# A change to a kernel

A Trainium2 kernel in raw Bass. Each change is traced through the code before it is run; then its result is given, and at the end why.

## The inputs

From the reference program:

~~~python
D_MODEL = 1024
BATCH = 1
SEQ = 256
DEPTH = 2
DEC_BATCH = 8
DEC_SEQ = 1
PAST_LEN = 1024
PAGE_SIZE = 128
N_A_LAYERS = DEPTH // 2
N_B_LAYERS = DEPTH - N_A_LAYERS
D_PLE = 256
D_FF = 2816
EPS = 1e-6
SSM_EXPAND = 2
D_INNER = SSM_EXPAND * D_MODEL
SSM_HEAD_DIM = 64
SSM_HEADS = D_INNER // SSM_HEAD_DIM
SSM_GROUPS = 8
HEADS_PER_GROUP = SSM_HEADS // SSM_GROUPS
D_STATE = 128
CONV_W = 4
CONV_DIM = D_INNER + 2 * SSM_GROUPS * D_STATE
SSD_CHUNK = 128
ATT_HEAD_DIM = 64
ATT_HEADS = D_MODEL // ATT_HEAD_DIM
ATT_KV_HEADS = 4
ATT_GROUP = ATT_HEADS // ATT_KV_HEADS
WINDOW = 128
Q_BLOCK = 128
ROPE_THETA = 10000.0
kernel_name = "yoco_mamba2_swa_sink_macaron_decoder_step"
F32 = jnp.float32
~~~

The reference program's inputs, by name, type and shape:

~~~text
x_prompt: float32 [1, 256, 1024]
x_sample: float32 [8, 1, 1024]
state_ssm: float32 [1, 8, 32, 64, 128]
state_conv: float32 [1, 8, 3, 4096]
cache_k: float32 [8, 128, 4, 64]
cache_v: float32 [8, 128, 4, 64]
p_prompt: float32 [2, 1, 256, 256]
p_sample: float32 [2, 8, 1, 256]
ffn1_norm: float32 [2, 1024]
ffn1_wi: float32 [2, 1024, 5632]
ffn1_wo: float32 [2, 2816, 1024]
mix_norm: float32 [2, 1024]
ffn2_norm: float32 [2, 1024]
ffn2_wi: float32 [2, 1024, 5632]
ffn2_wo: float32 [2, 2816, 1024]
ple_norm: float32 [2, 1024]
ple_gate: float32 [2, 1024, 1024]
ple_proj: float32 [2, 256, 1024]
ssm_in: float32 [1, 1024, 6176]
ssm_conv_w: float32 [1, 4, 4096]
ssm_conv_b: float32 [1, 4096]
ssm_dt_bias: float32 [1, 32]
ssm_a_log: float32 [1, 32]
ssm_d: float32 [1, 32]
ssm_norm: float32 [1, 2048]
ssm_out: float32 [1, 2048, 1024]
kv_norm: float32 [1024]
w_kv: float32 [1024, 512]
k_norm: float32 [64]
w_q: float32 [1, 1024, 1024]
q_norm: float32 [1, 64]
attn_sinks: float32 [1, 16]
w_o: float32 [1, 1024, 1024]
~~~

## The kernel

This version passes the check below. Parts that the changes do not touch are left out, as marked.

~~~python
from contextlib import ExitStack
import numpy as np
import concourse.bass as bass
from concourse import mybir
F32 = mybir.dt.float32
F32R = mybir.dt.float32r
ACT = mybir.ActivationFunctionType
ALU = mybir.AluOpType
AX = mybir.AxisListType
P = 128
D = 1024
KT = D // P
T = 256
SEQS = 8
N = T + SEQS
FT = 2816 // P
EPS = 1e-6
HEADS = 32
XT = 16
G = 8
CT = 32
WINDOW = 128
AH = 16
RING = 4
UNIT = KT * P
SCALE = 64 ** -0.5
STAGES = [("f1i0", 2 * FT), ("f1o0", FT), ("sin", 49), ("sout", XT), ("f2i0", 2 * FT), ("pp0", 2), ("f2o0", FT), ("pg0", 8),
          ("f1i1", 2 * FT), ("kv", 4), ("f1o1", FT), ("q", 8), ("o", 8), ("f2i1", 2 * FT), ("pp1", 2), ("f2o1", FT), ("pg1", 8)]
NU = sum(n for _, n in STAGES)
U0 = {}
for _name, _n in STAGES:
    U0[_name] = sum(n for _, n in STAGES[:len(U0)])
A0, _a = {}, 0
for _name, _n in STAGES:
    A0[_name] = _a
    if not (_name[:3] in ("f1o", "f2o") or _name in ("sout", "o")):
        _a += 4 * _n if _name[:2] == "pp" else _n
A0["end"] = _a
BSTAGE = {"f1o0": 0, "sout": 1, "f2o0": 2, "f1o1": 3, "o": 4, "f2o1": 5}
NORM = {"f1i0": 0, "sin": 1, "f2i0": 2, "pg0": 3, "f1i1": 4, "q": 5, "f2i1": 6, "pg1": 7}
POOLED = ["f1i0", "sin", "pg0", "f1i1", "q", "f2i1", "pg1"]
XREADY = {"f1i0": 0, "sin": 8, "f2i0": 16, "pg0": 24, "f1i1": 32, "q": 40, "f2i1": 48, "pg1": 56}
HREADY = {"f1o0": 0, "sout": FT, "f2o0": FT + XT, "f1o1": 2 * FT + XT, "o": 3 * FT + XT, "f2o1": 3 * FT + XT + 8}
HEAD_TILES, HEAD_BATCH = 10, 5
C_ID, C_TRI, C_ONE, C_BLK, C_ROT, C_COS, C_SIN, C_MASK = 0, 128, 256, 384, 512, 640, 640 + N, 640 + 2 * N
C_IND, C_SEL = C_MASK + 384, C_MASK + 388
C_EPS = C_SEL + G
C_WIN = C_EPS + 1
NC_ = C_WIN + 38
G_F1, G_MIX, G_F2, G_PLE, G_KV = 0, 16, 32, 48, 64
V_CW, V_CB, V_D, V_NG, V_ALOG, V_DTB, V_KN, V_QN, V_SINKD, V_SINK = 72, 200, 232, 248, 264, 265, 266, 267, 268, 269
NV = 269 + AH
DT_STEPS = 18
CHUNK0 = 3
H0_AT = 2
NORM_AT = [11, 12, 13, 14, 16, 17, 19, 21]
ROOT_AFTER = {1: (0, 2), 3: (2, 4), 5: (4, 6), 6: (6, 7), 7: (7, 8)}
APPLY_AT = [13, 14, 15, 16, 18, 19, 20, 21]
Z_AT = list(range(12)) + [15, 16, 17, 18]
SILU_AT = {9: (0, 8), 16: (8, 12), 19: (12, 16)}
SLOTS = NORM_AT[-1] + 1
def unit(base, i, j):
    return base + j + 4 * i, (base + j) // RING + i, (base + j) % RING
def trunk_kernel(nc, weights, xT, pT, cst, vec, convst, ssm0, kcT, vc_in, ck, cv,
                 y_out, ssm_p, conv_p, kv_p, ssm_s, conv_s, k_old, v_old, kv_new):
    dtx_rows = nc.dram_tensor("dtx_rows", (SEQS, XT * P), F32, kind="Internal").ap()
    with ExitStack() as ctx:
        def sb(name, shape, dt=F32):
            return ctx.enter_context(nc.sbuf_tensor(name, shape, dt))
        def sem(name):
            return ctx.enter_context(nc.semaphore(name))
        raw = sb("raw", [P, RING, UNIT])
        whi = sb("whi", [P, RING, UNIT], F32R)
        wlo = sb("wlo", [P, RING, UNIT], F32R)
        x = sb("x", [P, KT, N])
        xh = sb("xh", [P, KT, N], F32R)
        xl = sb("xl", [P, KT, N], F32R)
        sq = sb("sq", [P, KT * N])
        with nc.sbuf_tensor("h0", [P, 4, XT * P], F32) as h0buf_:
            h0buf = [h0buf_[:, b, :] for b in range(4)]
        hh = sb("hh", [P, FT, N], F32R)
        hl = sb("hl", [P, FT, N], F32R)
        xact = sb("xact", [P, CT, N])
        with nc.sbuf_tensor("xh2", [P, KT, N], F32R) as xh2, nc.sbuf_tensor("xl2", [P, KT, N], F32R) as xl2:
            pass
        zs = sb("zs", [P, XT, N])
        ph = sb("ph", [P, 2, N], F32R)
        pl = sb("pl", [P, 2, N], F32R)
        gu = sb("gu", [P, 4, N])
        rstd = sb("rstd", [P, N])
        cs = sb("cs", [P, NC_])
        vs = sb("vs", [P, NV])
        avec = sb("avec", [P, 1])
        gsq = sb("gsq", [P, 2, N])
        small = sb("small", [P, 1024])
        bank = [ctx.enter_context(nc.psum_tensor(f"bank{b}", [P, 512], F32)) for b in range(8)]
        ident, tri, ones = cs[:, C_ID:C_ID + P], cs[:, C_TRI:C_TRI + P], cs[:, C_ONE:C_ONE + P]
        eps = cs[:, C_EPS:C_EPS + 1]
        blk, rot = cs[:, C_BLK:C_BLK + P], cs[:, C_ROT:C_ROT + P]
        cosT, sinT, mask = cs[:, C_COS:C_COS + N], cs[:, C_SIN:C_SIN + N], cs[:, C_MASK:C_MASK + 384]
        sq3 = sq[:, :].rearrange("p (k n) -> p k n", k=KT)
        raw_landed = [sem(f"raw_landed{s}") for s in range(RING)]
        hi_ready = sem("hi_ready")
        lo_ready = sem("lo_ready")
        unit_used = sem("unit_used")
        a_free = sem("a_free")
        b_done = sem("b_done")
        b_free = sem("b_free")
        xh_ready = sem("xh_ready")
        xl_ready = sem("xl_ready")
        sq_ready = sem("sq_ready")
        sq_pair = sem("sq_pair")
        sums_done = sem("sums_done")
        std_ready = sem("std_ready")
        silu_done = sem("silu_done")
        h_ready = sem("h_ready")
        hh_ready = sem("hh_ready")
        hl_ready = sem("hl_ready")
        w_init = sem("w_init")
        init = sem("init")
        p_landed = sem("p_landed")
        ph_ready = sem("ph_ready")
        pl_ready = sem("pl_ready")
        pj_done = sem("pj_done")
        sig_done = sem("sig_done")
        dve_step = sem("dve_step")
        act_step = sem("act_step")
        pool_step = sem("pool_step")
        stored = sem("stored")
        x_final = sem("x_final")
        conv_raw = sem("conv_raw")
        conv_first = sem("conv_first")
        conv_sum = sem("conv_sum")
        conv_act = sem("conv_act")
        dt_d_step = sem("dt_d_step")
        dt_a_step = sem("dt_a_step")
        dec_sum = sem("dec_sum")
        dec_act = sem("dec_act")
        pre_p = sem("pre_p")
        pre_d = sem("pre_d")
        pre_a = sem("pre_a")
        dtx_tr = sem("dtx_tr")
        dtx_row = sem("dtx_row")
        dtx_out = sem("dtx_out")
        h0_landed = [sem(f"h0_landed{b}") for b in range(4)]
        h0_used = sem("h0_used")
        y_dec = sem("y_dec")
        ssd_in = sem("ssd_in")
        ssd_diff = sem("ssd_diff")
        ssd_sel = sem("ssd_sel")
        ssd_read = sem("ssd_read")
        ssd_exp = sem("ssd_exp")
        ssd_mm = sem("ssd_mm")
        ssd_part = sem("ssd_part")
        ssd_carry = sem("ssd_carry")
        ssd_isc = sem("ssd_isc")
        ssd_tr = sem("ssd_tr")
        ssd_y = sem("ssd_y")
        tok_ready = sem("tok_ready")
        z_silu = sem("z_silu")
        gated = sem("gated")
        gated_sq = sem("gated_sq")
        gated_sum = sem("gated_sum")
        gated_var = sem("gated_var")
        gated_std = sem("gated_std")
        gn_ready = sem("gn_ready")
        st_out = [sem("st_out0"), sem("st_out1")]
        conv_out = sem("conv_out")
        late_in = [sem("late_in0"), sem("late_in1")]
        late_out = sem("late_out")
        kvh_ready = sem("kvh_ready")
        kvl_ready = sem("kvl_ready")
        head_sq = sem("head_sq")
        head_sum = sem("head_sum")
        head_std = sem("head_std")
        head_inv = sem("head_inv")
        head_bc = sem("head_bc")
        head_n = sem("head_n")
        rot_done = sem("rot_done")
        roped = sem("roped")
        v_tr = sem("v_tr")
        v_tok = sem("v_tok")
        cache_in = sem("cache_in")
        old_out = sem("old_out")
        kv_out = sem("kv_out")
        dec_p = sem("dec_p")
        dec_d = sem("dec_d")
        dec_a = sem("dec_a")
        dec_a_go = sem("dec_a_go")
        s_done = sem("s_done")
        s_masked = sem("s_masked")
        s_max = sem("s_max")
        s_exp = sem("s_exp")
        s_prob = sem("s_prob")
        p_tr = sem("p_tr")
        p_read = sem("p_read")
        dec_o = sem("dec_o")
        dec_l = sem("dec_l")
        pv_done = sem("pv_done")
        block = ctx.enter_context(nc.Block())
        dd = small[0:64, 0:N]
        o_ = N
        dtT = [small[:, o_ + 32 * c:o_ + 32 * c + 32] for c in range(2)]
        o_ += 64
        da4 = [small[:, o_ + P * c:o_ + P * c + P] for c in range(2)]
        tok = sb("tok", [P, 2, 3, HEADS])
        da_bc = sb("da_bc", [P, SEQS, HEADS])
        da_d = sb("da_d", [P, XT, SEQS])
        dt_d = sb("dt_d", [P, XT, SEQS])
        dtx_d = sb("dtx_d", [P, XT, SEQS])
        bc_d = sb("bc_d", [P, G, SEQS])
        b_d = sb("b_d", [P, G, SEQS])
        c_d = sb("c_d", [P, G, SEQS])
        t1d = sb("t1d", [P, XT, SEQS])
        state = sb("state", [P, 2, 256])
        decraw = sb("decraw", [P, CT, SEQS])
        tail = sb("tail", [P, CT, 3])
        zf = zs[:, :, :].rearrange("p k n -> p (k n)")
        convs = zf[:, 8 * N:8 * N + 768].rearrange("p (k w s) -> p k w s", k=CT, w=3)
# ... lines 220 to 250 left out
        nsink = small[:, 30:30 + AH]
# ... lines 252 to 279 left out
        def _(pe):
# ... lines 281 to 329 left out
            def head_spread(n_):
# ... lines 331 to 335 left out
                for b in range(2):
                    mm = pe.matmul(bank[6 + n_ % 2][64 * b:64 * b + 64, 0:N], ident[0:20, 2 * n_ + b:2 * n_ + b + 1].to_broadcast([20, 64]),
# ... lines 338 to 366 left out
            def decode_step(e):
# ... lines 368 to 370 left out
                elif e == 5:
                    pe.wait_ge(dec_d, 2)
                    pe.transpose(bank[0][:, 128:256], sTd, ident)
                    pe.matmul(bank[0][0:64, 256:257], prod[0:64, 0:64], ones[0:64, 0:1], start=True, stop=True)
                    pe.matmul(bank[1][64:128, 256:257], prod[64:128, 0:64], ones[64:128, 0:1], start=True, stop=True).then_inc(dec_p, 1)
                elif e == 8:
                    pe.wait_ge(dec_d, 3)
                    pe.transpose(bank[0][:, 128:256], dP[:, 0:128], ident)
# ... lines 379 to 430 left out
            def chunk_in(k):
# ... lines 432 to 436 left out
                pe.transpose(bank[4][:, 128:256], xact[:, 16 + g, r], ident)
                pe.transpose(bank[4][:, 256:384], xact[:, 2 * g, r], ident)
                pe.transpose(bank[4][:, 384:512], xact[:, 2 * g + 1, r], ident).then_inc(ssd_in, 1)
# ... lines 440 to 462 left out
            def add_inter(g):
                pe.wait_ge(ssd_isc, g + 1)
                for n_ in range(2):
                    mm = pe.matmul(bank[6 + g % 2][:, 256 * n_ + 128:256 * n_ + 256], isc[:, 128 * n_:128 * n_ + 128], ident,
# ... lines 467 to 489 left out
            pe.transpose(bank[4][:, 0:64], dd[:, 0:128], ident[0:64, 0:64])
            pe.transpose(bank[4][:, 64:128], dd[:, 128:256], ident[0:64, 0:64]).then_inc(pre_p, 1)
# ... lines 492 to 506 left out
            for s_ in range(2, SLOTS):
# ... lines 508 to 518 left out
                    norm_sums(NORM_AT.index(s_))
                if s_ == SLOTS - 2:
                    pe.wait_ge(ssd_y, G)
                    for j in range(XT):
                        mm = pe.transpose(bank[3 + j // 4][0:SEQS, 128 * (j % 4):128 * (j % 4) + 128], dtx_d[:, j, :], ident)
                    mm.then_inc(dtx_tr, 1)
            pe.wait_ge(gated_var, G)
            pe.wait_ge(dtx_row, 1)
            stage_b("sout", XT, "f2i0")
            ffn_in("f2i0", 1)
            embed("pp0", 0)
            stage_b("f2o0", FT, "pg0")
            first_units_p("pg0", 2)
            ffn_in("f1i1", None, rh=xh2, rl=xl2)
            for j in range(4):
                unit_a("kv", 0, j, kv_wait=(j == 0))
            stage_b("f1o1", FT, "q")
            for t in range(HEAD_TILES + 6):
                if t < KT:
                    unit_a("q", 0, t, 3 if t < 4 else None, x_wait=(t == 0))
                if t == 0:
                    pe.wait_ge(b_free, 8 * 4)
                    for c in range(2):
                        for n_ in range(2):
                            mm = pe.transpose(bank[7][:, 256 * c + 128 * n_:256 * c + 128 * n_ + 128], vf[:, n_, 128 * c:128 * c + 128], ident)
                    mm.then_inc(v_tr, 1)
                if t == 1:
                    sums("q", 3)
                if t < HEAD_TILES:
                    head_sum_(t)
                if 0 <= t - 5 < HEAD_TILES:
                    head_spread(t - 5)
                if 0 <= t - 6:
                    head_rot(t - 6, kf[:, t - 6, :] if t < 8 else qf[:, t - 8, :])
                if t in (12, 13, 14):
                    for q in range(3 * (t - 12), min(3 * (t - 11), SEQS)):
                        decode_scores(q, 0)
            def scores(e):
                t, b = e // 2, e % 2
                hs = slice(64 * b, 64 * b + 64)
                if e == 0:
                    pe.wait_ge(roped, HEAD_TILES)
                if e >= 2:
                    pe.wait_ge(s_masked, e - 1)
                k = kf[hs, t // 4, :]
                pe.matmul(bank[4 + b][:, 0:128], qf[hs, t, 0:128], k[:, 0:128], start=True, stop=True)
                pe.matmul(bank[4 + b][:, 128:384], qf[hs, t, 128:256], k[:, 0:256], start=True, stop=True).then_inc(s_done, 1)
            def transposes(e):
                pe.wait_ge(s_prob, e + 1)
                if e >= 2:
                    pe.wait_ge(p_read, e - 1)
                for n_ in range(3):
                    mm = pe.transpose(bank[6 + e % 2][:, 128 * n_:128 * n_ + 128], sm[e % 3][:, 128 * n_:128 * n_ + 128], ident)
                mm.then_inc(p_tr, 1)
            def weighted_sum(e):
                t, b = e // 2, e % 2
                pe.wait_ge(p_read, e + 1)
                if t >= 2 and b == 0:
                    pe.wait_ge(hl_ready, HREADY["o"] + t - 1)
                ob = bank[2 + t % 2][64 * b:64 * b + 64, :]
                v_ = slice(64 * (2 * (t // 4) + b), 64 * (2 * (t // 4) + b) + 64)
                pe.matmul(ob[:, 0:128], vtok[:, 0, v_], pT_[e % 2][:, 0:128], start=True, stop=True)
                pe.matmul(ob[:, 128:256], vtok[:, 0, v_], pT_[e % 2][:, 128:256], start=True, stop=False)
                pe.matmul(ob[:, 128:256], vtok[:, 1, v_], pT_[e % 2][:, 256:384], start=False, stop=True).then_inc(pv_done, 1)
            scores(0)
            scores(1)
            pe.wait_ge(v_tok, 1)
            for e in range(AH + 3):
                if 0 <= e - 2 < AH:
# ... lines 588 to 593 stand in the diff
            pe.wait_ge(dec_l, 1)
            stage_b("o", 8, "f2i1")
            ffn_in("f2i1", 4)
            embed("pp1", 1)
            stage_b("f2o1", FT, "pg1")
            first_units_p("pg1", 5)
        @block.scalar
        def _(act):
            steps = [0]
            def round_unit(u, q, s):
                act.wait_ge(raw_landed[s], q * 16 + 16)
                act.wait_ge(unit_used, u + 1)
                act.activation(whi[:, s, :], raw[:, s, :], ACT.Copy).then_inc(hi_ready, 1)
            def ahead(stage, i, j):
                if U0[stage] + RING + j < NU:
                    round_unit(*unit(U0[stage] + RING, i, j))
            def ahead_all(stage, n):
                n -= 2
                if n >= 8:
                    with act.Fori(0, n // RING) as i:
                        for j in range(RING):
                            ahead(stage, i, j)
                for j in range(n // RING * RING if n >= 8 else 0, n):
                    ahead(stage, 0, j)
            def high_x(m, gain, xh=xh):
                act.activation(xh[:, m, :], x[:, m, :], ACT.Copy, scale=vs[:, gain + m:gain + m + 1]).then_inc(xh_ready, 1)
            def square_x(m):
                act.activation(sq3[:, m, :], x[:, m, :], ACT.Square).then_inc(sq_ready, 1)
            def split_tile(m, gain, xh=xh):
                high_x(m, gain, xh)
                square_x(m)
            def split_x(gain, b_stage, stage=None, n=0):
                for m in range(KT):
                    if b_stage is not None:
                        act.wait_ge(b_free, 8 * b_stage + m + 1)
                    split_tile(m, gain)
                for j in range(max(n - 2, 0), n):
                    ahead(stage, 0, j)
            def root(stage):
                act.wait_ge(sums_done, NORM[stage] + 1)
                act.activation(rstd[:, :], bank[4][:, 0:N], ACT.Sqrt, scale=1.0 / D, bias=eps).then_inc(std_ready, 1)
            def ffn_in(stage, out, ffn, aside=None):
                def silu(i, p):
                    act.wait_ge(a_free, A0[stage] + 4 * i + 2 * p + 1 + 4)
                    act.activation(gu[:, 2 * p, :], gu[:, 2 * p, :], ACT.Silu).then_inc(silu_done, 1)
                def round_h(i, p):
                    act.wait_ge(h_ready, FT * ffn + 2 * i + p + 1)
                    dst = hh[:, p, :] if isinstance(i, int) else hh[:, bass.ds(2 * i + p, 1), :].rearrange("p a n -> p (a n)")
                    act.activation(dst, gu[:, 2 * p + 1, :], ACT.Copy).then_inc(hh_ready, 1)
                ahead(stage, 0, 0)
                ahead(stage, 0, 1)
                if stage in NORM:
                    root(stage)
                act.preload_act_table(ACT.Silu)
                silu(0, 0)
                ahead(stage, 0, 2)
                round_h(0, 0)
                silu(0, 1)
                ahead(stage, 0, 3)
                round_h(0, 1)
                if aside:
                    aside()
                with act.Fori(1, 2 * FT // RING) as i:
                    ahead(stage, i, 0)
                    silu(i, 0)
                    ahead(stage, i, 1)
                    round_h(i, 0)
                    ahead(stage, i, 2)
                    silu(i, 1)
# ... lines 663 to 753 left out
            for s_ in range(2, SLOTS):
# ... lines 755 to 779 left out
                if s_ in APPLY_AT:
                    g = APPLY_AT.index(s_)
# ... lines 782 to 816 left out
            for e in range(AH + 4):
                if 0 <= e - 3 < AH:
# ... lines 819 to 825 left out
                if e < AH:
# ... lines 827 to 848 left out
        def _(dve):
# ... lines 850 to 868 left out
            def add_b(stage, n, scale, gain, after):
                b = BSTAGE[stage]
                for m in range(KT):
# ... lines 872 to 875 left out
                    dve.scalar_tensor_tensor(out=x[:, m, :], in0=bank[m][:, 0:N], scalar=scale, in1=x[:, m, :],
                                             op0=ALU.mult, op1=ALU.add).then_inc(b_free, 1)
# ... lines 878 to 940 left out
            def gates(gate, layer, gain):
                def gated_add(j):
# ... lines 943 to 945 left out
                    dve.tensor_tensor(x[:, j, :], x[:, j, :], t_, ALU.add).then_inc(x_final, 1)
# ... lines 947 to 970 left out
            def rope(n_, tile):
# ... lines 972 to 974 left out
                dve.tensor_tensor(tile, tile, aw[:, 2, :], ALU.add).then_inc(roped, 1)
# ... lines 976 to 996 left out
            dt_step(dve.tensor_scalar(t_, t_, vs[0:64, V_DTB:V_DTB + 1], None, ALU.add))
# ... lines 998 to 1000 left out
            dt_step(dve.tensor_scalar(r_, e_, 2.0, None, ALU.add))
# ... lines 1002 to 1005 left out
            for k in (15, 13, 11, 9, 7, 5, 3):
                dt_step(dve.scalar_tensor_tensor(out=a_, in0=a_, scalar=1.0 / k, in1=s2_, op0=ALU.add, op1=ALU.mult))
            dt_step(dve.scalar_tensor_tensor(out=a_, in0=a_, scalar=1.0, in1=s_, op0=ALU.add, op1=ALU.mult))
            dt_step(dve.scalar_tensor_tensor(out=a_, in0=a_, scalar=2.0, in1=m_, op0=ALU.mult, op1=ALU.add))
# ... lines 1010 to 1022 left out
            def conv_taps(i, p):
# ... lines 1024 to 1030 left out
                for k in range(3):
# ... lines 1032 to 1034 left out
                    dve.scalar_tensor_tensor(out=out, in0=xr[:, k:k + T], scalar=w, in1=out, op0=ALU.mult, op1=ALU.add).then_inc(conv_sum, 1)
# ... lines 1036 to 1046 left out
            for c in range(2):
                dve.tensor_copy(dtT[c], bank[4][:, 64 * c + 32:64 * c + 64])
                ins = dve.tensor_copy(da4[c].rearrange("p (k h) -> p k h", k=4), bank[4][:, 64 * c:64 * c + 32].unsqueeze(1).to_broadcast([P, 4, HEADS]))
            ins.then_inc(pre_d, 1)
            for k in (0, 32):
                ins = dve.tensor_tensor(dgl[k:k + 32], ident[k:k + 32, k:k + 32].unsqueeze(1).to_broadcast([32, SEQS, HEADS]),
                                        dd[k:k + 32, T:N].unsqueeze(2).to_broadcast([32, SEQS, HEADS]), ALU.mult)
            ins.then_inc(pre_d, 1)
            cw_ = lambda k: vs[:, V_CW + CT * k:V_CW + CT * k + CT].unsqueeze(2).to_broadcast([P, CT, SEQS])
            link(dve, dve_step, steps, dve.tensor_tensor(csum, decraw[:, :, :], cw_(3), ALU.mult))
            link(dve, dve_step, steps, dve.tensor_tensor(csum, csum, vs[:, V_CB:V_CB + CT].unsqueeze(2).to_broadcast([P, CT, SEQS]), ALU.add))
            for k in range(3):
                link(dve, dve_step, steps, dve.tensor_tensor(cwork, convs[:, :, k, :], cw_(k), ALU.mult))
                ins = dve.tensor_tensor(csum, csum, cwork, ALU.add)
                if k < 2:
                    link(dve, dve_step, steps, ins)
            ins.then_inc(dec_sum, 1)
            def z_take(s_):
                if s_ == 8:
                    dve.wait_ge(conv_out, 48)
                if s_ in Z_AT:
                    t = Z_AT.index(s_)
                    take(zs[:, t, :], "sin", 33 + t, banks=2)
            z_take(0)
            ahead("sin", 0, 33)
            dve.wait_ge(dec_act, 1)
            dve.tensor_copy(b_d[:, :, :], xact[:, 16:24, T:N])
            link(dve, dve_step, steps, dve.tensor_copy(c_d[:, :, :], xact[:, 24:32, T:N]))
            dve.tensor_tensor(bc_d[:, :, :], b_d[:, :, :], c_d[:, :, :], ALU.mult).then_inc(pre_d, 1)
            dve.wait_ge(pre_p, 2)
            cum_ps = bank[5][:, 0:128].rearrange("p (c k h) -> p c k h", c=2, k=2)
            dve.tensor_copy(tok[:, :, 0, :], cum_ps[:, :, 0, :])
            link(dve, dve_step, steps, dve.tensor_copy(tok[:, :, 2, :], cum_ps[:, :, 1, :]))
            dve.tensor_tensor(tok[:, :, 1, :], tok[:, :, 2, :], tok[:, :, 0, :], ALU.subtract).then_inc(pre_d, 1)
            dve.tensor_copy(ident_r, ident)
            dve.tensor_scalar(mask_r, tri, -1.0, 1e30, ALU.add, ALU.mult)
            dve.wait_ge(pre_a, 1)
            for k in (32, 96):
                ins = dve.tensor_tensor(cum4[k:k + 32], bank[2][k:k + 32, 0:256], cum4[k:k + 32].bitcast(F32), ALU.subtract)
            link(dve, dve_step, steps, ins)
            for c in range(2):
                R = diffR[c].rearrange("p (k l) -> p k l", k=4)
                ind = lambda n0, n1: cs[n0:n1, C_IND:C_IND + 4].unsqueeze(2).to_broadcast([n1 - n0, 4, P])
                cum_ = cum4[:, P * c:P * c + P].bitcast(F32)
                dve.tensor_tensor(R[0:64], cum_[0:64].unsqueeze(1).to_broadcast([64, 4, P]), ind(0, 64), ALU.mult)
                dve.tensor_copy(R[64:128], ind(64, 128))
                dve.tensor_copy(diffL[c][0:64], ones[0:64])
                ins = dve.tensor_scalar(diffL[c][64:128], cum_[64:128], -1.0, None, ALU.mult)
            ins.then_inc(pre_d, 1)
            z_take(1)
            ahead("sin", 0, 34)
            dve.wait_ge(pre_a, 2)
            dve.tensor_tensor(tok[:, :, 1, :], tok[:, :, 1, :], small[:, N:N + 64].rearrange("p (c h) -> p c h", c=2), ALU.mult).then_inc(tok_ready, 1)
            dve.wait_ge(pre_p, 3)
            for b in range(2):
                hs = slice(64 * b, 64 * b + 64)
                spread = lambda ps: ps[hs, 0:256].rearrange("p (s k b) -> p b k s", s=SEQS, b=2)[:, b]
                dve.tensor_copy(da_d[hs, :, :], spread(bank[6]))
                ins = dve.tensor_copy(dt_d[hs, :, :], spread(bank[7]))
            link(dve, dve_step, steps, ins)
            dve.tensor_tensor(dtx_d[:, :, :], xact[:, 0:16, T:N], dt_d[:, :, :], ALU.mult)
            dve.tensor_copy(bc_d[:, :, :], bank[3][:, 0:64])
            dve.tensor_copy(da_bc[:, :, :], bank[6][:, 0:256]).then_inc(pre_d, 1)
            def decode_y():
                dve.wait_ge(h0_used, 8)
                dve.wait_ge(pre_a, 3)
                link(dve, dve_step, steps, dve.tensor_tensor(t1d[:, :, :], bank[2][:, 0:128].rearrange("p (k s) -> p k s", k=XT), da_d[:, :, :], ALU.mult))
                link(dve, dve_step, steps, dve.tensor_tensor(dt_d[:, :, :].rearrange("p (g t) s -> p g t s", g=G), bc_d[:, :, :].unsqueeze(2).to_broadcast([P, G, 2, SEQS]),
                                                             dtx_d[:, :, :].rearrange("p (g t) s -> p g t s", g=G), ALU.mult))
                link(dve, dve_step, steps, dve.tensor_tensor(t1d[:, :, :], t1d[:, :, :], dt_d[:, :, :], ALU.add))
                xd = xact[:, 0:XT, T:N]
                link(dve, dve_step, steps, dve.tensor_tensor(xd, xd, vs[:, V_D:V_D + XT].unsqueeze(2).to_broadcast([P, XT, SEQS]), ALU.mult))
                dve.tensor_tensor(xd, xd, t1d[:, :, :], ALU.add).then_inc(y_dec, 1)
            def by_head(a):
                return a.rearrange("p (h w) -> p h w", h=4)
            def heads(a):
                return a.unsqueeze(2).to_broadcast([P, 4, 64])
            def chunk_in(k):
                g, c = k // 2, k % 2
                dve.wait_ge(ssd_in, k + 1)
                if k == 0:
                    dve.wait_ge(tok_ready, 1)
                if k >= 2:
                    dve.wait_ge(ssd_part, k - 1)
                dve.tensor_copy(cbb[k % 2], bank[4][:, 0:256])
                dve.tensor_tensor(by_head(xdt[k % 2]), by_head(bank[4][:, 256:512]), heads(dtT[c][:, 4 * g:4 * g + 4]), ALU.mult)
                dve.tensor_tensor(by_head(xte[k % 2]), by_head(bank[4][:, 256:512]), heads(tok[:, c, 1, 4 * g:4 * g + 4]), ALU.mult).then_inc(ssd_read, 1)
            def carry(k):
                g, c = k // 2, k % 2
                dve.wait_ge(ssd_part, k + 1)
                if c == 0:
                    dve.tensor_copy(h1, bank[3][:, 0:256]).then_inc(ssd_carry, 1)
                    return
                if g > 0:
                    dve.wait_ge(ssd_tr, g)
                dve.tensor_tensor(by_head(isc), by_head(bank[3][:, 256:512]), heads(tok[:, 1, 0, 4 * g:4 * g + 4]), ALU.mult).then_inc(ssd_isc, 1)
                link(dve, dve_step, steps, dve.tensor_tensor(by_head(h1), by_head(h1), heads(tok[:, 1, 2, 4 * g:4 * g + 4]), ALU.mult))
                if g >= 2:
                    dve.wait_ge(st_out[g % 2], 16 * (g // 2))
                dve.tensor_tensor(state[:, g % 2, :], h1, bank[3][:, 0:256], ALU.add).then_inc(ssd_carry, 1)
            def decay(k):
                dve.wait_ge(ssd_exp, k + 1)
                dve.wait_ge(ssd_read, k + 1)
                dve.tensor_tensor(by_head(Dm[k % 2]), by_head(Dm[k % 2]), cbb[k % 2][:, 0:128].unsqueeze(1).to_broadcast([P, 4, P]), ALU.mult).then_inc(ssd_mm, 1)
            def finish(g):
                dve.wait_ge(ssd_tr, g + 1)
                for n_ in range(2):
                    xt_ = xact[:, 2 * g + n_, 0:T]
                    ins = dve.scalar_tensor_tensor(out=xt_, in0=xt_, scalar=vs[:, V_D + 2 * g + n_:V_D + 2 * g + n_ + 1],
                                                   in1=bank[6 + g % 2][:, 256 * n_:256 * n_ + 256], op0=ALU.mult, op1=ALU.add)
                ins.then_inc(ssd_y, 1)
            def low_z(t):
                dve.wait_ge(hh_ready, HREADY["sout"] + t + 1)
                dve.tensor_tensor(hl[:, t, :], zs[:, t, :], hh[:, t, :].bitcast(F32), ALU.subtract).then_inc(hl_ready, 1)
            for s_ in range(2, SLOTS):
                z_take(s_)
                if s_ == H0_AT + SEQS:
                    decode_y()
                if s_ in NORM_AT:
                    g = NORM_AT.index(s_)
                    dve.wait_ge(z_silu, 1 + (g > 3) + (g > 5))
                    dve.wait_ge(ssd_y, g + 1)
                    dve.tensor_tensor(zs[:, 2 * g:2 * g + 2, :], zs[:, 2 * g:2 * g + 2, :], xact[:, 2 * g:2 * g + 2, :], ALU.mult).then_inc(gated, 1)
                k = s_ - CHUNK0
                if 0 <= k < 2 * G:
                    chunk_in(k)
                if 0 <= k - 3 < 2 * G and k % 2 == 1:
                    finish((k - 3) // 2)
                if 0 <= k < 2 * G:
                    decay(k)
                if 0 <= k - 1 < 2 * G:
                    carry(k - 1)
                if s_ in Z_AT:
                    ahead("sin", 0, 33 + Z_AT.index(s_))
                if s_ in APPLY_AT:
                    g = APPLY_AT.index(s_)
                    dve.wait_ge(gated_std, [g >= g0 for g0, _ in ROOT_AFTER.values()].count(True))
                    link(dve, dve_step, steps, dve.reciprocal(xact[:, 2 * g, :], xact[:, 2 * g, :]))
                    for t in (2 * g, 2 * g + 1):
                        dve.scalar_tensor_tensor(out=zs[:, t, :], in0=zs[:, t, :], scalar=vs[:, V_NG + t:V_NG + t + 1],
                                                 in1=xact[:, 2 * g, :], op0=ALU.mult, op1=ALU.mult).then_inc(gn_ready, 1)
                    low_z(2 * g)
                    low_z(2 * g + 1)
                if s_ == SLOTS - 2:
                    dve.wait_ge(dtx_tr, 1)
# ... lines 1192 to 1204 left out
                ahead("kv", 0, j)
            ahead_all("f1o1", FT)
            add_b("f1o1", FT, 0.5, G_MIX + 8, "q")
            for t in range(HEAD_TILES + 6):
                if t == 1:
                    row_factor("q")
                    take(qf[:, 0, :], "q", 0)
                    take(qf[:, 1, :], "q", 1)
                    dve.wait_ge(v_tr, 1)
                    dve.tensor_copy(vtok, bank[7][:, :].rearrange("p (c n) -> p c n", c=2)).then_inc(v_tok, 1)
                if 2 <= t < KT:
                    take(qf[:, t, :], "q", t)
                if 0 <= t - 5 < HEAD_TILES:
                    head_norm(t - 5, kf[:, t - 5, :] if t < 7 else qf[:, t - 7, :], V_KN if t < 7 else V_QN)
                if 0 <= t - 6:
                    rope(t - 6, kf[:, t - 6, :] if t < 8 else qf[:, t - 8, :])
                if t < KT:
                    ahead("q", 0, t)
                if t == HEAD_BATCH - 1:
                    head_inverse(0)
                if t == HEAD_TILES - 1:
                    head_inverse(1)
            def decode_step(n_):
                dve.wait_ge(dec_p, n_)
                if n_ == 1:
                    dve.tensor_copy(sTd[:, 0:64], bank[0][:, 0:64])
                    dve.tensor_copy(sTd[:, 64:128], bank[1][:, 0:64]).then_inc(dec_d, 1)
                    dve.tensor_tensor(prod.rearrange("p (a b) -> p a b", a=2)[:, 0, :].rearrange("p (s k i) -> p s k i", s=SEQS, k=2),
                                      qf[:, :, T:N].rearrange("p (k i) s -> p s k i", k=2),
                                      kf[:, :, T:N].rearrange("p k s -> p s k").unsqueeze(3).to_broadcast([P, SEQS, 2, 4]), ALU.mult).then_inc(dec_d, 1)
                elif n_ == 2:
                    dve.tensor_scalar(dS[:, 0:128], bank[0][:, 128:256], SCALE, None, ALU.mult)
                    dve.tensor_scalar(dS[0:64, 128:129], bank[0][0:64, 256:257], SCALE, None, ALU.mult)
                    link(dve, dve_step, steps, dve.tensor_scalar(dS[64:128, 128:129], bank[1][64:128, 256:257], SCALE, None, ALU.mult))
                    link(dve, dve_step, steps, dve.tensor_reduce(dm[:, 0:1], dS, AX.X, ALU.max))
                    link(dve, dve_step, steps, dve.tensor_scalar(dm[:, 0:1], dm[:, 0:1], vs[:, V_SINKD:V_SINKD + 1], None, ALU.max))
                    dve.tensor_scalar(dm[:, 1:2], dm[:, 0:1], -1.0, None, ALU.mult).then_inc(dec_a_go, 1)
                elif n_ == 3:
                    dve.tensor_copy(pTd, bank[0][:, 128:256]).then_inc(dec_d, 1)
                else:
                    for b in range(2):
                        hs = slice(64 * b, 64 * b + 64)
                        od3 = od[hs, :].rearrange("p (s k i) -> p s k i", s=SEQS, k=2)
                        link(dve, dve_step, steps, dve.tensor_tensor(od3, bank[1][hs, 128 + 64 * b:192 + 64 * b].rearrange("p (s k i) -> p s k i", s=SEQS, k=2),
                                                                     vf[hs, :, T:N].rearrange("p k s -> p s k").unsqueeze(3).to_broadcast([64, SEQS, 2, 4]), ALU.mult))
                        ins = dve.tensor_tensor(o32[hs].rearrange("p (k i) s -> p s k i", k=2), od3,
                                                bank[0][hs, 0:64].rearrange("p (s k i) -> p s k i", s=SEQS, k=2), ALU.add)
                    ins.then_inc(dec_d, 1)
            def decode_prob():
                dve.wait_ge(dec_a, 1)
                link(dve, dve_step, steps, dve.tensor_tensor(dm[:, 4:5], dm[:, 2:3], dm[:, 3:4], ALU.add))
                link(dve, dve_step, steps, dve.reciprocal(dm[:, 4:5], dm[:, 4:5]))
                link(dve, dve_step, steps, dve.tensor_scalar(dP, dP, dm[:, 4:5], None, ALU.mult))
                dve.tensor_scalar(dgP, ident, dP[:, 128:129], None, ALU.mult).then_inc(dec_d, 1)
            def maxima(e):
                b = e % 3
                dve.wait_ge(s_done, e + 1)
                if e >= 3:
                    dve.wait_ge(p_tr, e - 2)
                dve.scalar_tensor_tensor(out=sm[b], in0=bank[4 + e % 2][:, 0:384], scalar=SCALE, in1=mask, op0=ALU.mult, op1=ALU.add).then_inc(s_masked, 1)
                dve.wait_ge(s_masked, e + 1)
                dve.tensor_reduce(mx[b][:, 0:1], sm[b][:, 0:128], AX.X, ALU.max)
                link(dve, dve_step, steps, dve.tensor_reduce(mx[b][:, 1:2], sm[b][:, 128:384], AX.X, ALU.max))
                dve.tensor_scalar(nmx[b], mx[b], -1.0, nsink[:, e:e + 1], ALU.mult, ALU.min).then_inc(s_max, 1)
            def probabilities(e):
                b = e % 3
                dve.wait_ge(s_exp, e + 1)
                link(dve, dve_step, steps, dve.tensor_tensor(rr[b], rs[b], es[b], ALU.add))
                link(dve, dve_step, steps, dve.reciprocal(rr[b], rr[b]))
# ... lines 1274 to 1280 stand in the diff
                    probabilities(e - 1)
                if e == 4:
                    decode_step(1)
                if e == 6:
                    decode_step(2)
                if e == 8:
                    decode_prob()
                if e == 9:
                    decode_step(3)
                if e == 14:
                    decode_step(4)
# ... lines 1292 to 1299 stand in the diff
            add_b("o", 8, 1.0, G_F2 + 8, "f2i1")
            ffn_in("f2i1", "f2o1", 3, lambda: low_p(1))
            embed("pp1", 1)
            ahead_all("f2o1", FT)
            add_b("f2o1", FT, 0.5, G_PLE + 8, "pg1")
            gates("pg1", 1, None)
        @block.gpsimd
        def _(pool):
            steps = [0]
            def add_squares(stage):
                n = 4 * POOLED.index(stage)
                first = 8 * NORM[stage]
                two = lambda t: sq[:, N * t:N * t + 2 * N]
                pool.wait_ge(sq_ready, first + 4)
                pool.tensor_tensor(two(0), two(0), two(2), ALU.add).then_inc(sq_pair, 1)
                pool.wait_ge(sq_ready, first + 8)
                pool.tensor_tensor(two(4), two(4), two(6), ALU.add).then_inc(sq_pair, 1)
                pool.wait_ge(sq_pair, n + 2)
                pool.tensor_tensor(two(0), two(0), two(4), ALU.add).then_inc(sq_pair, 1)
                pool.wait_ge(sq_pair, n + 3)
                pool.tensor_tensor(sq3[:, 0, :], sq3[:, 0, :], sq3[:, 1, :], ALU.add).then_inc(sq_pair, 1)
            add_squares("f1i0")
            pool.dma_start(k_old, ck).then_inc(old_out, 16)
            pool.dma_start(v_old, cv).then_inc(old_out, 16)
            add_squares("sin")
            pool.wait_ge(sums_done, 2)
            for q in range(4):
                pool.dma_start(h0buf[q], ssm0[q]).then_inc(h0_landed[q], 16)
            pool.wait_ge(dec_sum, 1)
            pool.wait_ge(conv_sum, 3 * CT)
            pool.dma_start(conv_p, tail[:, :, :]).then_inc(conv_out, 16)
            pool.dma_start(conv_s[:, :, 0:2, :], convs[:, :, 1:3, :]).then_inc(conv_out, 16)
            pool.dma_start(conv_s[:, :, 2, :], decraw[:, :, :]).then_inc(conv_out, 16)
            for q in range(4, SEQS):
                pool.wait_ge(h0_used, q - 3)
                pool.dma_start(h0buf[q % 4], ssm0[q]).then_inc(h0_landed[q % 4], 16)
            for g in range(G):
                pool.wait_ge(ssd_carry, 2 * g + 2)
                pool.dma_start(ssm_p[:, 256 * g:256 * g + 256], state[:, g % 2, :]).then_inc(st_out[g % 2], 16)
            pool.wait_ge(dtx_row, 1)
            pool.dma_start(dtx_rows, dtxt).then_inc(dtx_out, 16)
            pool.wait_ge(dtx_out, 16)
            pool.wait_ge(pre_a, 3)
            pool.wait_ge(ssd_y, G)
            for q in range(SEQS):
                if q > 0:
                    pool.wait_ge(late_out, 16 * q)
                pool.dma_start(lateA, ssm0[q]).then_inc(late_in[0], 16)
                pool.dma_start(lateB, dtx_rows[q:q + 1, :].to_broadcast([P, XT * P])).then_inc(late_in[1], 16)
                pool.wait_ge(late_in[0], 16 * (q + 1))
                pool.tensor_tensor(lateA.rearrange("p (h w) -> p h w", h=HEADS), lateA.rearrange("p (h w) -> p h w", h=HEADS),
                                   da_bc[:, q, :].unsqueeze(2).to_broadcast([P, HEADS, 64]), ALU.mult)
                pool.wait_ge(late_in[1], 16 * (q + 1))
                link(pool, pool_step, steps, pool.tensor_tensor(lateB.rearrange("p (g w) -> p g w", g=G), lateB.rearrange("p (g w) -> p g w", g=G),
                                                                b_d[:, :, q].unsqueeze(2).to_broadcast([P, G, 256]), ALU.mult))
                link(pool, pool_step, steps, pool.tensor_tensor(lateA, lateA, lateB, ALU.add))
                pool.dma_start(ssm_s[q], lateA).then_inc(late_out, 16)
            pool.wait_ge(late_out, 16 * SEQS)
            pool.wait_ge(gn_ready, XT)
            pool.dma_start(kc, kcT).then_inc(cache_in, 16)
            pool.dma_start(vc, vc_in).then_inc(cache_in, 16)
            add_squares("pg0")
            add_squares("f1i1")
            add_squares("q")
            pool.wait_ge(roped, 2)
            pool.wait_ge(v_tok, 1)
            pool.dma_start(kv_p[0], kf[:, :, 128:256]).then_inc(kv_out, 16)
            pool.dma_start(kv_p[1], vf[:, :, 128:256]).then_inc(kv_out, 16)
            pool.dma_start(kv_new[0], kf[:, :, T:N]).then_inc(kv_out, 16)
            pool.dma_start(kv_new[1], vf[:, :, T:N]).then_inc(kv_out, 16)
# ... lines 1370 to 1409 left out
def kernel(**inputs):
# ... lines 1411 to 1415 left out
    weights = np.concatenate([
# ... lines 1417 to 1421 left out
        in_a(a["w_q"][0].reshape(D, AH, 64)[:, perm].reshape(D, D)), in_b(a["w_o"][0].reshape(AH, 64, D)[perm].reshape(D, D)),
# ... lines 1423 to 1436 left out
    v += [np.broadcast_to(sinks[perm][None, :], (P, AH))]
# ... lines 1438 to 1468 left out
~~~

## The check

Each version is built for the chip and then run in the instruction-level simulator with its race detector on. The run must end, and the outputs must be finite and agree with the reference within bounds. A version can fail by a data race, a semaphore race, a deadlock, NaN or inf, wrong values, a read of memory that it has not written, or a refusal by the build. The simulator fills memory that was never written with NaN and refuses most reads of bytes that still belong to an earlier tile.

## Change 1, to the kernel above

~~~diff
--- before.py
+++ after.py
@@ -588,6 +588,8 @@
                     transposes(e - 2)
                 if 0 <= e - 3:
                     weighted_sum(e - 3)
+                for n_ in range(3):
+                    pe.matmul(bank[1][:, 384:512], ident, ident, start=True, stop=True)
                 if e + 2 < AH:
                     scores(e + 2)
                 decode_step(e)
@@ -1274,7 +1276,7 @@
                 dve.tensor_scalar(sm[b][:, 0:128], sm[b][:, 0:128], rr[b][:, 0:1], None, ALU.mult)
                 dve.tensor_scalar(sm[b][:, 128:384], sm[b][:, 128:384], rr[b][:, 1:2], None, ALU.mult).then_inc(s_prob, 1)
             link(dve, dve_step, steps, dve.tensor_scalar(nsink, vs[:, V_SINK:V_SINK + AH], -1.0, None, ALU.mult))
-            for e in range(AH + 4):
+            for e in range(AH + 5):
                 if e < AH:
                     maxima(e)
                 if 0 <= e - 1 < AH:
@@ -1292,8 +1294,8 @@
                 if e == 16:
                     dve.wait_ge(dec_o, 1)
                     dve.tensor_tensor(hl[:, 0:KT, T:N], o32, hh[:, 0:KT, T:N].bitcast(F32), ALU.subtract).then_inc(dec_l, 1)
-                if e >= 5 and e % 2 == 1:
-                    t = (e - 5) // 2
+                if e >= 6 and e % 2 == 0:
+                    t = (e - 6) // 2
                     dve.wait_ge(hh_ready, HREADY["o"] + t + 1)
                     dve.tensor_tensor(hl[:, t, 0:T], bank[2 + t % 2][:, 0:T], hh[:, t, 0:T].bitcast(F32), ALU.subtract).then_inc(hl_ready, 1)
             ahead_all("o", 8)
~~~

### Trace

1. The diff, in order.
 - PE attention loop, `range(AH + 3)`: three added `pe.matmul(bank[1][:, 384:512], ident, ident, start=True, stop=True)` per trip, between `weighted_sum(e - 3)` and `scores(e + 2)`. They touch bank 1, bytes 1536 to 2048, all 128 partitions, with no wait and no increment.
 - DVE loop: `range(AH + 4)` becomes `range(AH + 5)`, so e runs 0..20.
 - DVE `hl` subtraction: odd e from 5, t = (e-5)//2, becomes even e from 6, t = (e-6)//2. It touches `hl`, banks 2 and 3, `hh_ready`, `hl_ready`.

2. Are the new operands legal? `ident` is fp32 SBUF [128,128]. The output is 128 fp32 columns, inside one 2 KiB bank, and TensorE writes PSUM. `cs` already feeds earlier transposes through `ident`. Legal.

3. Does the DVE shift keep the count? Old trips: e = 5, 7, ..., 19 give t = 0..7. New trips: e = 6, 8, ..., 20 give t = 0..7. There are eight increments of `hl_ready` either way. At e = 20, `if e < AH` and `0 <= e - 1 < AH` (19 < 16) are false, so nothing else is repeated.

4. Can the later `hl` deadlock PE? `weighted_sum(4)` has t = 2, b = 0 and runs at PE e = 7, waiting for `HREADY["o"] + 1`, given at DVE e = 6. Before it, DVE e = 6 needs `maxima(6)`: `s_done` 7 from `scores(6)` at PE e = 4, and `p_tr` 4 from `transposes(3)` at PE e = 5. It also needs `dec_p` 2 from PE e = 5 and `hh_ready` for t = 0, whose data is `weighted_sum(0)` and `(1)` at PE e = 3 and 4. All precede PE e = 7.
 Middle: t = 4 is at DVE e = 14, needed by `weighted_sum(12)` at PE e = 15, while `maxima(14)` needs `transposes(11)` at PE e = 13. Last guarded: t = 5 at DVE e = 16, needed by `weighted_sum(14)` at PE e = 17. No cycle in the printed lines; the ACT body is largely left out.

5. Who else uses bank 1 during the loop? DVE `decode_step(1)` reads `bank[1][:, 0:64]`; `decode_step(2)` reads `bank[1][64:128, 256:257]`; `decode_step(4)` reads `bank[1][hs, 128 + 64 * b:192 + 64 * b]`. The columns 384:512 overlap none of these. The Trainium skill's PSUM page, however, says two engines may not be in the same bank and quadrant at once, even at disjoint columns, and asks for guarding by bank × quadrant. So each DVE read must be ordered against every filler.

6. First read, `decode_step(1)`, at DVE e = 4 after `probabilities(3)`. Is the PE e = 5 filler behind it? Ahead of that filler PE runs `transposes(3)`, waiting `s_prob` 4, and `weighted_sum(2)`, waiting `p_read` 3. `s_prob` 4 comes from `probabilities(3)`, which precedes `decode_step(1)` on DVE. `weighted_sum(2)` has t = 1, so takes no `hl_ready` wait. A wait that does cover the read, `pe.wait_ge(dec_d, 2)`, is in `decode_step(5)`, after the filler in the same trip. The filler is therefore unordered with the `bank[1][:, 0:64]` copy.

7. Second read, `decode_step(2)` at DVE e = 6. PE gives `dec_p` at the end of e = 5. The e = 6 filler stands behind `transposes(4)` (`s_prob` 5, from DVE e = 5) and `weighted_sum(3)` (`p_read` 4, b = 1, no `hl_ready` wait). Neither follows `decode_step(2)`. At e = 7, `weighted_sum(4)` does wait on the `hl` made after that read, so only the e = 6 filler escapes. Partitions 64 to 127 are in both accesses, so quadrants do not separate them.

8. Third read, `decode_step(4)` at DVE e = 14: its PE producer lines are left out, so it is not needed here.

9. `start=True` also clears bank 1's bits over all quadrants. Whether a bank 1 accumulation group is open across a trip depends on lines left out. The printed column 256 group is a single matmul with start and stop, so it is unharmed.

10. Weighing: the DVE shift balances and closes. The fillers carry no wait, and at e = 5 and e = 6 nothing places them before or after DVE reads of the same bank. The missing ordering holds on every schedule and is met before any value is compared. The forecast is a PSUM bank conflict reported as a data race.

Verdict before the run: it fails with a data race (chance of passing: 7 in 100).

### Result

The version failed with a data race.

~~~text
PsumBankConflict: PSUM bank conflict (core 0): DVE READ(bank1) and the earlier PE WRITE(bank1) both use PSUM bank 1, partitions 0-31, and nothing orders them: the earlier instruction is PE instruction #7342 and engine DVE is only synchronized with PE instructions through #7333.
Prior Instruction I-4079 :  PE Matmult out=[dt.float32@bank1_set+384:[[512, 128], [1, 128]]] in=[dt.float32@cs_set:[[1603, 128], [1, 128]], dt.float32@cs_set:[[1603, 128], [1, 128]]] start_tensor_calc=True stop_tensor_calc=True tile_size=(128, 128) tile_position=(0, 0) 
Current Instruction I-8625 : DVE TensorCopy out=[dt.float32@small_set+464:[[1024, 128], [1, 64]]] in=[dt.float32@bank1_set:[[512, 128], [1, 64]]]  update:S[dec_d]++1
~~~

## Trying a fix

Step 6 found this: PE #7342 is a filler, and the DVE TensorCopy is the `bank[1][:, 0:64]` read, synchronized only through #7333. Bank 1's later reads need cover too. Bank `6 + (e + 1) % 2` already has it: `weighted_sum(e - 3)` waits for its `p_read`.

~~~diff
--- before.py
+++ after.py
@@ -590,5 +590,5 @@
                     weighted_sum(e - 3)
                 for n_ in range(3):
-                    pe.matmul(bank[1][:, 384:512], ident, ident, start=True, stop=True)
+                    pe.matmul(bank[6 + (e + 1) % 2][:, 384:512], ident, ident, start=True, stop=True)
                 if e + 2 < AH:
                     scores(e + 2)
~~~

From e = 3 each filler follows the `p_read` of the transposes last held by its bank, and the next `p_tr` there comes later. At e = 0 to 2 the `roped` and `v_tok` waits cover the earlier users, likely also the left-out head readers. Columns 384:512 lie beyond the transposes' 384 columns, and no count changes. The remaining risk is an unseen reader of banks 6 and 7, or a fault in the `hl` shift; both seem small. Chance of passing: 89 in 100.

The patched version passed the check.

The run confirms that the patched version has no race and no deadlock in the simulator, with the `hl` shift in place; it was not run on a chip. The patch cures the fault: all three fillers per trip stay in place without new waits, and only their choice of bank 1 is given up. Cover for the first trips' left-out readers, and need at `decode_step(4)`, were guesses at left-out lines. The cover from `e = 3` also takes for granted that the left-out reader of banks 6 and 7 waits for `p_tr` and gives `p_read` when its read is done.

## Why change 1 failed

The deciding rule counts bank and quadrant, not columns: the Trainium skill's PSUM page says that a TensorE write and a VectorE read may not overlap in time there. By that page such an overlap raises PSUM_COLLISION and colliding reads mostly return wrong data, so the fault is real on a chip too wherever the two overlap in time (not run). Before the change no filler existed, and the printed bank 1 matmul in `decode_step(5)` stood behind `dec_d` 2.

The trace in hindsight. Step 6 found the read that the report names, and step 5 supplied its rule. The `e = 5` filler that step 6 follows is unordered with that read, but the report does not say which trip's filler #7342 is. The line that gives `dec_p` 1 is left out, so it may be the `e = 4` filler, which the step did not look at. Steps 4, 8 and 9 leaned on left-out lines. The patched version keeps the `range(AH + 5)` shift, so its pass settles step 4 for the simulator: no deadlock there. Step 7's exposure, the `e = 6` filler against `decode_step(2)`, follows from the printed lines unless the left-out reader that gives `p_read` 4 itself waits for `decode_step(2)`, and it was not reported separately; the patched version removes it. Step 8's third read stays undecided, and no longer matters once no filler touches bank 1.

To carry over. When matmuls are added to a PSUM bank that another engine reads, check that each one is ordered, before or after, against every access of that bank and quadrant by the other engine; disjoint columns do not help.
